# A change to a kernel

A Trainium2 kernel in raw Bass. Each change is traced through the code before it is run; then its result is given, and at the end why.

## The inputs

From the reference program:

~~~python
D_MODEL = 1024
BATCH = 1
SEQ = 512
DEPTH = 2
MLSTM_HEADS = 4
MLSTM_DH = 64
MLSTM_CHUNK = 64
CONV_K = 4
HGRN_HEADS = 4
HGRN_DK = 64
HGRN_DV = 64
HGRN_CHUNK = 32
SWA_Q_HEADS = 8
SWA_KV_HEADS = 2
SWA_DH = 64
WINDOW = 128
ROPE_THETA = 500000.0
ROT_DIM = SWA_DH // 4
D_FF = 4 * D_MODEL
PLE_DIM = 256
EPS = 1e-6
MLSTM_W = MLSTM_HEADS * MLSTM_DH
HGRN_KW = HGRN_HEADS * HGRN_DK
HGRN_VW = HGRN_HEADS * HGRN_DV
SWA_QW = SWA_Q_HEADS * SWA_DH
SWA_KVW = SWA_KV_HEADS * SWA_DH
MIX_W = MLSTM_W + HGRN_VW + SWA_QW
IN_SPLITS = (MLSTM_W, MLSTM_W, MLSTM_W, MLSTM_W, MLSTM_HEADS, MLSTM_HEADS,
             HGRN_KW, HGRN_KW, HGRN_VW, HGRN_VW, SWA_QW, SWA_KVW, SWA_KVW)
IN_W = 4 * MLSTM_W + 2 * MLSTM_HEADS + 2 * HGRN_KW + 2 * HGRN_VW + SWA_QW + 2 * SWA_KVW
N_MIXERS = 3
NORM_EPS = 1e-6
BLOCK = 128
NEG_INF = -1e30
SWA_HEADS = 16
SWA_KV_HEADS_2 = 4
SWA_HEAD_DIM = D_MODEL // SWA_HEADS
SWA_GROUP = SWA_HEADS // SWA_KV_HEADS_2
SWA_WINDOW = 128
RWKV_HEAD_DIM = 64
def setup_inputs(seed=0):
    out = dict(first_inputs(seed))
    for name, value in second_inputs(seed + 1).items():
        if name != "x":
            out[name + "_2"] = value
    return out
def setup_inputs(seed=0):
    import zlib
    import numpy as np
    out = dict(_drawn_inputs(seed))
    spreads = {}
    factors = {'mlstm_conv_b': 6.212,
     'mlstm_norm_g': 3.077,
     'hgrn_lb_logits': 8.0,
     'hgrn_norm_g': 2.853,
     'swa_q_norm_g': 8.0,
     'swa_k_norm_g': 8.0,
     'swa_sinks': 43.776,
     'ple_norm_g': 6.588,
     'ffn_conv_b_2': 5.32,
     'swa_q_gain_2': 8.0,
     'swa_k_gain_2': 8.0,
     'swa_sinks_2': 8.0,
     'rwkv_w1_2': 4.353,
     'rwkv_w2_2': 4.658,
     'rwkv_lnx_w_2': 4.765,
     'rwkv_lnx_b_2': 44.607}
    for name, (base, spread) in spreads.items():
        noise = np.random.default_rng([zlib.crc32(name.encode()), seed]).standard_normal(out[name].shape)
        drawn = base * np.exp(spread * noise) if base else spread * noise
        out[name] = jnp.asarray(drawn.astype(out[name].dtype))
    for name, factor in factors.items():
        out[name] = (out[name] * factor).astype(out[name].dtype)
    return out
~~~

## The kernel

This version passes the check below. Parts that the changes do not touch are left out, as marked.

~~~python
import math
from contextlib import ExitStack, contextmanager
import numpy as np
import concourse.bass as bass
from concourse import mybir
F32 = mybir.dt.float32
F32R = mybir.dt.float32r
I32 = mybir.dt.int32
ALU = mybir.AluOpType
ACT = mybir.ActivationFunctionType
AX_X = mybir.AxisListType.X
P = 128
# ... lines 13 to 30 left out
SPLIT = 2
# ... lines 32 to 110 left out
def stage(nc, name, *signals):
    with ExitStack() as held:
        sems, numbers = {}, []
        for signal in signals:
# ... lines 115 to 334 left out
class Tables:
    signals = ("r_steps", "r_angles", "r_acts", "r_tables")
# ... lines 337 to 383 left out
class Preparation:
    signals = ("p_biased", "a_squared", "a_sums", "a_root", "a_k_turned", "a_k_rows", "a_rot", "a_rstd", "a_scales", "a_spread", "a_normed",
# ... lines 386 to 388 left out
    def __init__(self, nc, m, f, scratch, tables=None):
# ... lines 390 to 394 left out
        if tables:
            self.signals += tables.signals
# ... lines 397 to 661 left out
class Attended:
    signals = ("q_bands_in", "r_tables", "b_squared", "b_k_sums", "b_sums", "b_k_root", "b_root", "b_k_turned",
# ... lines 664 to 802 left out
class SecondTable:
    signals = ("r_positions_in", "r_steps")
# ... lines 805 to 820 left out
def mixers(nc, m, f, dst, table=None):
    signals = ["a_parts", "a_scored", "a_max", "a_scaled_max", "a_neg", "a_sink", "a_exp", "a_den", "a_rec", "a_scaled", "a_turned", "a_pt", "a_summed",
# ... lines 823 to 827 left out
    if table:
        signals += table.signals
    with ExitStack() as tmp, stage(nc, f"mixers{f.layer}", *signals) as (block, s):
# ... lines 831 to 1258 left out
                for e in range(2):
                    lo = e * HD
                    mm = nc.tensor.matmul(m.ps[:, 4 + e, right(n)], f.y[lo:lo + HD, MK + pair, j * P:(j + 1) * P], f.y[lo:lo + HD, MQ + pair, right(n)],
                                          start=True, stop=True)
                mm.then_inc(s["c_scored"], 1)
            def outputs(n):
                pair, j = units[n]
                pe.wait_ge(s["c_weighted"], n + 1)
                if j == 0 and pair == 1:
                    pe.wait_ge(s["c_taken"], 2)
                    pe.wait_ge(s["c_den"], 2)
                for e in range(2):
                    mm = nc.tensor.matmul(m.ps[0:HD + 32, 6 + e, right(n)], f.memory[:, j, 2 * pair + e, :], weights[:, n % 2, e, right(n)],
                                          start=(j == 0), stop=(j == NT - 1), skip_group_check=True)
                mm.then_inc(s["c_summed"], 1)
            for n in range(U + 1):
                if n < U:
                    yield MEMORY + UNIT * n
                    spreads(n)
                    yield MEMORY + UNIT * n + 0.5
                    scores(n)
                if n >= 1:
                    yield MEMORY + UNIT * n + 1.5
                    outputs(n - 1)
            yield MEMORY + UNIT * U + 4
            pe.wait_ge(s["c_squared"], 2)
            pe.wait_ge(s["c_taken"], 4)
            for t in range(2):
                mm = nc.tensor.matmul(m.ps[:, 6, :], const("sums", t * P), c_squares[:, t, :], start=(t == 0), stop=(t == 1))
            mm.then_inc(s["c_sums"], 1)
            yield MEMORY + UNIT * U + 10
            pe.wait_ge(s["c_rstd"], 1)
            for t in range(2):
                nc.tensor.matmul(m.ps[:, 6 + t, :], const("back", t * P), den[:], start=True, stop=True).then_inc(s["c_back"], 1)
        @block.gpsimd
        def _(pool):
            gated_pool(pool)
        @block.scalar
        def _(act):
            weave(attention_act(act), gated_act(act), memory_act(act))
        @block.tensor
        def _(pe):
            weave(attention_pe(pe), gated_pe(pe), memory_pe(pe))
        @block.vector
        def _(dve):
            weave(attention_dve(dve), gated_dve(dve), memory_dve(dve), *([table.dve(dve, s)] if table else []))
        if table:
            @block.sync
            def _(sp):
                table.sp(sp, s)
BANKS = 6
LATE = 4
FIRST_SPLIT = 3
NORM_BANK, POST_BANK = 7, 6
class Linear:
    def __init__(self, weights, base, tiles, ks, rhs, arrived, parts=1, after_first=None, on_act=None, on_dve=None, on_pool=None, last=0, in_step=False, urgent=False):
        self.weights, self.base, self.tiles, self.ks, self.parts = weights, base, tiles, ks, parts
        self.rhs, self.arrived, self.after_first = rhs, arrived, after_first
        self.in_step, self.urgent = in_step, urgent
        self.on_act, self.on_dve, self.on_pool, self.last = on_act, on_dve, on_pool, last
        self.slot, self.place, self.banks = 0, [], BANKS
    def used(self, t):
        return self.slot + (t + 1) * self.parts
    def bank(self, t):
        return self.place[t] % self.banks
    def wait_free(self, eng, s, t):
        eng.wait_ge(s["bank_free"][self.bank(t)], self.place[t] // self.banks + 1)
class Small:
    def __init__(self, emit, on_act):
        self.emit, self.on_act, self.on_dve, self.on_pool, self.urgent = emit, on_act, None, None, False
        self.place, self.banks = [], BANKS
    bank, wait_free = Linear.bank, Linear.wait_free
class Weights:
    def __init__(self, nc, held, name, ks):
        def sb(what, shape, dtype):
            return held.enter_context(nc.sbuf_tensor(f"{name}_{what}", shape, dtype))
        self.ring = sb("ring", [P, RING, ks * P], F32)
        self.w_hi = sb("w_hi", [P, SPLIT, ks * P], F32R)
# ... lines 1337 to 1343 stand in the diff
        lin.slot, lin.banks = len(slots), banks
        for t in range(lin.tiles):
            lin.place.append(tiles)
            slots += [(lin, t, part) for part in range(lin.parts)]
            tiles += 1
            for small, u in behind.get((lin, t), ()):
                small.place.append(tiles)
                tiles += 1
    def steps(n):
        if n < 0:
            return
        lin, t, part = slots[n]
        if part == lin.parts - 1:
            yield lin, t
            yield from behind.get((lin, t), ())
            if t == lin.tiles - 1:
                for more in range(lin.last):
                    yield lin, lin.tiles + more
    def divided(n):
        todo = list(steps(n))
        first = 1 if todo and todo[0][0].urgent and todo[0][1] == todo[0][0].tiles - 1 else 0
        return todo[:first], todo[first:]
    with stage(nc, name, f"loaded*{RING}", "w_hi_ready", "w_lo_ready", "slots_used", "small_done", f"bank_free*{banks}", *signals) as (block, s):
        @block.sync
        def _(sp):
# ... lines 1369 to 1374 stand in the diff
                if sp_behind and part == lin.parts - 1 and (lin, t) in sp_behind:
                    sp_behind[lin, t](sp, s)
            if sp_last:
                sp_last(sp, s)
        @block.tensor
        def _(pe):
            for _ in range(warming):
                nc.tensor.matmul(m.ps[:, NORM_BANK, :], m.ones, m.c[:, 0:S], start=True, stop=True)
            def products(n, first, last):
                lin, t, part = slots[n]
                tile = lin.place[t]
                if first == 0:
                    if part == 0 and tile >= banks:
                        pe.wait_ge(s["bank_free"][tile % banks], tile // banks)
                    pe.wait_ge(s["w_lo_ready"], n + 1)
                into = m.ps[:, tile % banks, :]
                for k in range(first, last):
                    if t == 0:
                        lin.arrived(pe, s, part * lin.ks + k)
                    hi, lo = lin.rhs(part * lin.ks + k)
                    w_hi, w_lo = (x[:, n % SPLIT, k * P:(k + 1) * P] for x in (w.w_hi, w.w_lo))
                    ends = part == lin.parts - 1 and k == lin.ks - 1
                    nc.tensor.matmul(into, w_hi, hi, start=(part == 0 and k == 0), stop=False, skip_group_check=True)
                    nc.tensor.matmul(into, w_hi, lo, start=False, stop=False, skip_group_check=True)
                    mm = nc.tensor.matmul(into, w_lo, hi, start=False, stop=ends, skip_group_check=True)
                if last == lin.ks:
                    mm.then_inc(s["slots_used"], 1)
                    followed(lin, t, part)
            def followed(lin, t, part):
                if part == lin.parts - 1:
                    if lin.after_first and t in lin.after_first:
                        lin.after_first[t](pe, s)
                    for small, u in behind.get((lin, t), ()):
                        tile = small.place[u]
                        if tile >= banks:
                            pe.wait_ge(s["bank_free"][tile % banks], tile // banks)
                        small.emit(pe, s, u, m.ps[:, tile % banks, :]).then_inc(s["small_done"], 1)
            n = 0
            while n < len(slots):
                lin, t, part = slots[n]
                early = lin.ks - LATE
                if lin.in_step and t == 0:
                    for first, last in ((0, early), (early, lin.ks)):
                        products(n, first, last)
                        products(n + 1, first, last)
                    n += 2
                else:
                    products(n, 0, lin.ks)
                    n += 1
        @block.scalar
        def _(act):
            split = set()
            def rounded(n):
                if n not in split:
                    split.add(n)
                    width = slots[n][0].ks * P
                    act.wait_ge(s["loaded"][n % RING], 16 * (n // RING + 1))
                    if n >= SPLIT:
                        act.wait_ge(s["slots_used"], n - SPLIT + 1)
                    nc.scalar.activation(w.w_hi[:, n % SPLIT, 0:width], w.ring[:, n % RING, 0:width], ACT.Copy).then_inc(s["w_hi_ready"], 1)
            if act_first:
                act_first(act, s, rounded)
            for n in range(len(slots) + SPLIT):
                ahead, behind_split = divided(n - SPLIT)
                for lin, t in ahead:
                    lin.on_act(act, s, lin, t)
                if n < len(slots):
                    rounded(n)
                for lin, t in behind_split:
                    if lin.on_act:
                        lin.on_act(act, s, lin, t)
        @block.vector
        def _(dve):
            split = set()
            def rest(n):
                if n not in split:
                    split.add(n)
                    width = slots[n][0].ks * P
                    dve.wait_ge(s["w_hi_ready"], n + 1)
                    nc.vector.tensor_tensor(w.w_lo[:, n % SPLIT, 0:width], w.ring[:, n % RING, 0:width], w.w_hi[:, n % SPLIT, 0:width].bitcast(F32),
                                            ALU.subtract).then_inc(s["w_lo_ready"], 1)
            if dve_first:
                dve_first(dve, s, rest)
            for n in range(len(slots) + SPLIT):
                ahead, behind_split = divided(n - SPLIT)
# ... lines 1460 to 1467 left out
        def _(pool):
            if pool_first:
                pool_first(pool, s)
# ... lines 1471 to 1474 left out
class Normed:
    def __init__(self, nc, m, w, name, gain, hi, lo):
        self.nc, self.m, self.w, self.name, self.gain, self.hi, self.lo = nc, m, w, name, gain, hi, lo
        words = ("hi_ready", "lo_ready", "squared", "added", "summed", "root", "rstd")
        self.signals = tuple(f"{name}_{word}" for word in words)
# ... lines 1480 to 1521 left out
class Split:
    def __init__(self, nc, name, src, hi, lo):
        self.nc, self.name, self.src, self.hi, self.lo = nc, name, src, hi, lo
        self.signals = (f"{name}_hi_ready", f"{name}_lo_ready")
# ... lines 1526 to 1579 left out
def squared_relu_mlp(nc, m, a, layer, normed, then, hidden, post):
    half = FFT // 2
    sq = m.sq
    linears = []
    for n in range(2):
        def on_dve(dve, s, lin, t, n=n):
# ... lines 1586 to 1594 left out
            if n == 0:
                post.dve(dve, s, t)
        def on_act(act, s, lin, t, n=n):
# ... lines 1598 to 1600 left out
            if n == 0:
                post.act(act, s, t)
# ... lines 1603 to 1606 left out
        after = {0: post.sums} if n == 0 else None
        linears.append(Linear(a["w_up"], layer * FFT + n * half, half, DT, normed.rhs, normed.arrived, 1, after, on_act, on_dve, on_pool, last=1))
        source = Hidden(hidden.tile, half)
        source.arrived = hidden.arrived_from(n * half)
        linears.append(added_to_x(nc, m, a["w_down"], layer * (DT * 4) + n * (DT * 2), DT, source, then if n == 1 else None, parts=2))
    return linears
class PostNorm:
    def __init__(self, nc, m, e, square, squares, rstd, gain, normed):
        self.nc, self.m, self.e, self.square, self.squares, self.rstd, self.gain, self.normed = nc, m, e, square, squares, rstd, gain, normed
        self.signals = ("post_squared", "post_added", "post_summed", "post_root", "post_rstd", "post_scaled")
# ... lines 1617 to 1741 left out
MLP_SIGNALS = ("hid_in", "hid_hi", "hid_lo", "gate_ready", "gated", "gate_added", "biased")
def first_and_second_block(nc, m, a, y, tiles, more_tables, vec_swa):
    with ExitStack() as held:
        def sb(name, shape, dtype=F32):
            return held.enter_context(nc.sbuf_tensor(f"first_{name}", shape, dtype))
        vecs = sb("vec", [P, DEPTH, V1_W])
        m.sin = sb("sin", [P, S])
        m.cos = sb("cos", [P, S])
        m.masks = sb("masks", [P, MASKS_W])
        bands = sb("bands", [P, BANDS1_W])
        gates = sb("gates", [P, S])
        log_lb, log_1m = sb("log_lb", [P, DEPTH, 2]), sb("log_1m", [P, DEPTH, 2])
        scales, a_col, rot_q = sb("scales", [P, 2, NT, 8]), sb("a_col", [P, 4 * NT]), sb("rot_q", [P, P])
        def column(layer, name, n):
            return vecs[:, layer, V1[name]:V1[name] + n]
        def prepared(layer):
            return Mixed(nc, m, layer, vecs[:, layer, :], (log_lb[:, layer, :], log_1m[:, layer, :]), y, gates, bands, (scales[:], a_col[:], rot_q[:]))
        with ExitStack() as own:
            w = Weights(nc, own, "in", DT)
            more_whole, more = two_views(nc, own, "in_more", [P, 2 * DT + 9, S])
            normed = Normed(nc, m, w, "in_norm", column(0, "in_g", DT), more[:, 0:DT, :], more[:, DT:2 * DT, :])
            normed.wait_x = lambda eng, s, t: eng.wait_ge(s["x_in"][t], 16)
            normed.wait_ones = lambda eng, s: eng.wait_ge(s["consts_in"], 16)
            found = prepared(0)
            prep = Preparation(nc, m, found, more_whole[:, 2 * DT:, :], Tables(nc, m, vecs, log_lb, log_1m, more_whole[:, 2 * DT:, :]))
            x_act, x_dve = first_steps(normed)
            def act_first(act, s, split):
                for t in range(DT):
                    act.dma_start(m.x[:, t, :], a["x_t"][:, t, :]).then_inc(s["x_in"][t], 16)
                act.wait_ge(s["vec_in"], 16)
                x_act(act, s, split)
            def dve_first(dve, s, split):
                nc.vector.memset(m.eps[:], EPS)
                nc.vector.memset(m.one[:], 1.0)
                x_dve(dve, s, split)
            def pool_first(pool, s):
                for t in range(DT):
                    normed.pool(pool, s, t)
            def sp_first(sp, s):
                sp.dma_start(vecs[:, 0, :], a["vec1"][0]).then_inc(s["vec_in"], 16)
            def constants_in(sp, s):
                sp.dma_start(m.c[:], a["consts"]).then_inc(s["consts_in"], 16)
            def positions_in(sp, s):
                sp.dma_start(prep.tables.positions, a["positions"]).then_inc(s["positions_in"], 16)
                sp.dma_start(vecs[:, 1, :], a["vec1"][1]).then_inc(s["tables_in"], 16)
            later = [(m.masks[:], a["masks"]), (bands[:], a["bands1"]), *more_tables]
            def tables_in(sp, s):
                for dst, src in later:
                    sp.dma_start(dst, src).then_inc(s["tables_in"], 16)
            def sp_last(sp, s):
                sp.wait_ge(s["tables_in"], 16 * (len(later) + 1))
            linears = in_projection(nc, m, a, 0, normed, vecs[:, 0, :], y, gates[:], prep)
            chain(nc, "in", m, w, linears,
                  ("x_in*8", "vec_in", "consts_in", "positions_in", "tables_in", "biased", *normed.signals, *prep.signals),
                  act_first, dve_first, pool_first, sp_first, sp_last,
                  sp_behind={(linears[0], 0): constants_in, (linears[1], 0): positions_in, (linears[1], 4): tables_in})
        for layer in range(DEPTH):
            vec = vecs[:, layer, :]
            mixers(nc, m, found, m.h, SecondTable(nc, m, a) if layer == DEPTH - 1 else None)
            with ExitStack() as own:
                w = Weights(nc, own, f"mlp{layer}", DT)
                more_whole, more = two_views(nc, own, f"mlp{layer}_more", [P, 26, S])
                hidden = Hidden(lambda k: tiles[:, 16 + k, :] if k < 6 else more[:, k - 6, :], FFT // 2)
                mixed = Split(nc, "mixed", m.h, more[:, 0:DT, :], more[:, DT:2 * DT, :])
                pt = m.sq[:, 0:2, :]
                embedded = Split(nc, "embedded", pt, more[:, 16:18, :], more[:, 18:20, :])
                mlp_norm = Normed(nc, m, w, "mlp_norm", column(layer, "mlp_g", DT), tiles[:, 0:DT, :], tiles[:, DT:2 * DT, :])
                gate_norm = Normed(nc, m, w, "gate_norm", column(layer, "ple_g", DT), tiles[:, 0:DT, :], tiles[:, DT:2 * DT, :])
                post = PostNorm(nc, m, m.h, more_whole[:, 22:24, :], more_whole[:, 24, :], more_whole[:, 25, :], column(layer, "post_g", DT), mlp_norm)
                if layer == 0:
                    gain = column(1, "in_g", DT)
                else:
                    gain = m.token_gain
                    attended = Attended(nc, m, y, vec_swa)
                next_norm = Normed(nc, m, w, "next_norm", gain, more[:, 0:DT, :], more[:, DT:2 * DT, :])
                linears = [added_to_x(nc, m, a["w_out"], layer * DT, DT, mixed, mlp_norm), post.linear(a, layer, embedded),
                           *squared_relu_mlp(nc, m, a, layer, mlp_norm, gate_norm, hidden, post),
                           gated_embedding(nc, m, a, layer, gate_norm, m.h, next_norm, None if layer == 0 else attended)]
                if layer == 0:
                    found = prepared(1)
                    prep = Preparation(nc, m, found, more_whole[:, 2 * DT:2 * DT + 9, :])
                    linears += in_projection(nc, m, a, 1, next_norm, vecs[:, 1, :], y, gates[:], prep)
                    more_signals, sp_behind, banks = prep.signals, None, BANKS
                else:
# ... lines 1826 to 1837 stand in the diff
def conv_ffn(nc, m, a, vec, layer, normed, hidden, acc):
    sq = m.sq
    linears, at = [], 0
    for n, tiles in enumerate(FFN_PARTS):
        count = 2 * tiles
        def weight(tap, t, at=at):
            return vec[:, V2["conv_w"] + tap * 2 * GT + 2 * at + t:V2["conv_w"] + tap * 2 * GT + 2 * at + t + 1]
        def bias(t, at=at):
            return vec[:, V2["conv_b"] + 2 * at + t:V2["conv_b"] + 2 * at + t + 1]
        def on_dve(dve, s, lin, t, at=at, count=count, weight=weight, n=n):
            if n == 0 and t == 0:
                normed.invert(dve, s)
            if t < count:
                dve.wait_ge(s["slots_used"], lin.used(t))
                nc.vector.tensor_tensor(sq[:, t % 4, :], m.ps[:, lin.bank(t), :], m.rstd[:], ALU.mult).then_inc(s["bank_free"][lin.bank(t)], 1)
            if 2 <= t < 2 + count:
                j = t - 2
                dve.wait_ge(s["centred"], 2 * at + j + 1)
                nc.vector.scalar_tensor_tensor(out=acc[:, j % 4, 1:S], in0=sq[:, j % 4, 0:S - 1], scalar=weight(0, j), in1=acc[:, j % 4, 1:S],
                                               op0=ALU.mult, op1=ALU.add).then_inc(s["first_tap"], 1)
                dve.wait_ge(s["first_tap"], 2 * at + j + 1)
                nc.vector.scalar_tensor_tensor(out=acc[:, j % 4, 0:S - 1], in0=sq[:, j % 4, 1:S], scalar=weight(2, j), in1=acc[:, j % 4, 0:S - 1],
                                               op0=ALU.mult, op1=ALU.add).then_inc(s["taps"], 1)
            if t >= 4 and t % 2 == 0 and t < 4 + count:
                p = t // 2 - 2
                dve.wait_ge(s["taps"], 2 * at + 2 * p + 2)
                dve.wait_ge(s["gate_ready"], at + p + 1)
                if at + p >= 4:
                    dve.wait_ge(s["hid_lo"], at + p - 3)
                nc.vector.tensor_tensor(sq[:, 4 + p % 4, :], acc[:, 2 * p % 4, :], acc[:, (2 * p + 1) % 4, :], ALU.mult).then_inc(s["hid_in"], 1)
        def on_act(act, s, lin, t, at=at, count=count, weight=weight, bias=bias, n=n):
            if n == 0 and t == 0:
                normed.root(act, s)
            if 1 <= t < 1 + count:
                j = t - 1
                lin.wait_free(act, s, j)
                if 2 * at + j >= 4:
                    act.wait_ge(s["hid_in"], (2 * at + j) // 2 - 1)
                nc.scalar.activation(acc[:, j % 4, :], sq[:, j % 4, :], ACT.Identity, scale=weight(1, j), bias=bias(j)).then_inc(s["centred"], 1)
            if t >= 3 and t % 2 == 1 and t < 3 + count:
                p = (t - 3) // 2
                act.wait_ge(s["taps"], 2 * at + 2 * p + 1)
                nc.scalar.activation(acc[:, 2 * p % 4, :], acc[:, 2 * p % 4, :], ACT.Silu).then_inc(s["gate_ready"], 1)
            if t >= 5 and t % 2 == 1 and t < 5 + count:
                p = (t - 5) // 2
                act.wait_ge(s["hid_in"], at + p + 1)
                nc.scalar.activation(hidden.hi(p), sq[:, 4 + p % 4, :], ACT.Copy).then_inc(s["hid_hi"], 1)
        def on_pool(pool, s, lin, t, at=at, count=count):
            if t < count and t % 2 == 1:
                p = t // 2
                pool.wait_ge(s["hid_hi"], at + p + 1)
                nc.gpsimd.tensor_tensor(hidden.lo(p), sq[:, 4 + p % 4, :], hidden.hi(p).bitcast(F32), ALU.subtract).then_inc(s["hid_lo"], 1)
        linears.append(Linear(a["w_ffn_up"], layer * (2 * GT) + 2 * at, count, DT, normed.rhs, normed.arrived, 1, {0: normed.sums} if n == 0 else None,
                              on_act, on_dve, on_pool, last=4))
        source = Hidden(hidden.tile, hidden.count)
        source.arrived = hidden.arrived_from(at)
        linears.append(added_to_x(nc, m, a[f"w_ffn_down{n}"], layer * DT, tiles, source, in_step=True))
        at += tiles
    return linears
def out_and_ffn(nc, m, a, name, w_out, vec, layer, out_t=None, inputs=None):
    with ExitStack() as own:
        def sb(what, shape, dtype):
            return own.enter_context(nc.sbuf_tensor(f"{name}_{what}", shape, dtype))
        w = Weights(nc, own, name, max(FFN_PARTS))
        hid = sb("hid", [P, 2 * max(FFN_PARTS), S], F32R)
        parts = sb("x_parts", [P, 2 * DT, S], F32R)
        acc = sb("acc", [P, 4, S], F32)
        mixed = Split(nc, "mixed", m.h, hid[:, 0:DT, :], hid[:, DT:2 * DT, :])
        normed = Normed(nc, m, w, "ffn_norm", vec[:, V2["ch_g"]:V2["ch_g"] + DT], parts[:, 0:DT, :], parts[:, DT:2 * DT, :])
        hidden = Hidden(lambda k: hid[:, k, :], max(FFN_PARTS))
        linears = [added_to_x(nc, m, w_out, 0, DT, mixed, normed), *conv_ffn(nc, m, a, vec, layer, normed, hidden, acc)]
        signals = ["stored", *mixed.signals, *normed.signals, "hid_in", "hid_hi", "hid_lo", "centred", "first_tap", "taps", "gate_ready"]
        behind = None
        if inputs:
            wkv = WkvInputs(nc, m, a, w, own, inputs, hid, parts, acc)
            wkv.follow(linears[-1])
            linears += wkv.linears
            signals += wkv.signals
            behind = wkv.behind
        act_first, dve_first = first_steps(mixed)
        def sp_last(sp, s):
            for t in range(DT):
# ... lines 1920 to 1926 stand in the diff
    OUT = 4
    def __init__(self, nc, m, a, w, own, inputs, hid, parts, acc):
        self.nc, self.m, self.w, self.acc = nc, m, w, acc
        self.vec, gain, self.keep, self.x_kept = inputs
        self.gain = gain
        self.a = a
        self.low = own.enter_context(nc.sbuf_tensor("wkv_low", [P, S], F32))
        self.wide = own.enter_context(nc.sbuf_tensor("wkv_wide", [P, D], F32))
        self.first_mu = own.enter_context(nc.sbuf_tensor("wkv_first_mu", [P, 2, DT], F32))
        self.table = own.enter_context(nc.sbuf_tensor("wkv_table", [P, 1], F32))
        self.low_g = self.kept_h = w.square
        self.out = w.ring[:, :, DT * P:DT * P + S]
        self.tok = Normed(nc, m, w, "tok", gain, None, None)
        self.signals = ["tok_squared", "tok_added", "tok_summed", "tok_root", "tok_rstd", "mu_ready", "h_ready", "kept_ready", "near_ready", "edges_ready", "xx_ready",
                        "mixed", "mix_hi", "mix_lo", "low_ready", "low_hi", "low_lo", "wide_in", "x_saved",
                        f"kept*{self.OUT}"]
        first = [parts[:, k, :] for k in range(2 * DT)]
        second = [hid[:, k, :] for k in range(2 * DT)]
        third = [hid[:, 2 * DT + k, :] for k in range(DT)] + [m.x_parts[:, k, :] for k in range(DT)]
        self.homes = {"r": first, "w": second, "k": third, "a": first, "v": second, "g": third}
        self.order = ["r", "w", "k", "a", "v", "g"]
        self.mu = {"r": 0, "w": 1, "k": 2, "v": 3, "a": 4, "g": 5}
        low_g = first[0:2], first[2:4]
        r = self.product("r", a["w_r"], DT, R_, {t: [("w", 2 * t), ("w", 2 * t + 1)] if t < 4 else [("k", 2 * t - 8), ("k", 2 * t - 7)] for t in range(DT)})
        w1 = self.product("w", a["w_w1"], 1, None, {})
        k = self.product("k", a["w_k"], DT, K_, {t: [("a", 2 * t), ("a", 2 * t + 1)] if t < 4 else [("v", 2 * t - 8), ("v", 2 * t - 7)] for t in range(DT)})
        a1 = self.product("a", a["w_a1"], 1, None, {})
        v = self.product("v", a["w_v"], DT, V_, {t: [("g", 2 * t), ("g", 2 * t + 1)] if t < 4 else [] for t in range(DT)})
        g1 = self.product("g", a["w_g1"], 2, None, {})
        self.small_g = low_g
        g2 = Linear(a["w_g2"], 0, DT, 2, lambda j: (low_g[0][j], low_g[1][j]), lambda pe, s, j: pe.wait_ge(s["low_lo"], j + 1), 1, None, self.gate_taken, last=1)
        self.linears = [r, w1, k, a1, v, g1, g2]
        self.backs = [Small(self.back_emit(n), self.back_taken(n)) for n in range(2)]
        at = [0, 0, 2, 4, 6, 8, 10, 13, 16]
        self.behind = {(lin, t): [(self.backs[n], u) for u in range(at[t], at[t + 1])] for n, lin in enumerate((k, v)) for t in range(DT)}
        self.leaving = []
        for lin in (r, k, v, g2):
            for t in range(DT):
                self.leaving += [(lin, t), *self.behind.get((lin, t), ())]
        self.number = {tile: n for n, tile in enumerate(self.leaving)}
        self.whats = {r: R_, k: K_, v: V_, g2: G_}
    def input_number(self, which, k):
        return self.order.index(which) * DT + k
    def product(self, which, weights, tiles, what, next_inputs):
        home = self.homes[which]
        def arrived(pe, s, k):
            if which == "r" and k == 0:
                self.tok.sums(pe, s)
            pe.wait_ge(s["mix_lo"], self.input_number(which, k) + 1)
        def on_dve(dve, s, lin, t):
            if what is not None and t < DT:
                dve.wait_ge(s["slots_used"], lin.used(t))
                self.wait_out(dve, s, lin, t)
                self.nc.vector.tensor_copy(self.out[:, self.number[lin, t] % self.OUT, :], self.m.ps[:, lin.bank(t), :]).then_inc(s["bank_free"][lin.bank(t)], 1)
            for i, k in next_inputs.get(t, ()):
                self.mix(dve, s, i, k)
            if which == "g" and t >= 1:
                self.low_rest(dve, s, t - 1)
        def on_act(act, s, lin, t):
            for i, k in next_inputs.get(t, ()):
                self.mix_hi(act, s, i, k)
            if what is not None:
                self.store(act, s, self.number[lin, t] - 1)
            elif which in "wa":
                n = "wa".index(which)
                act.wait_ge(s["slots_used"], lin.used(t))
                if n == 1:
                    act.wait_ge(s["small_done"], 16)
                    self.nc.scalar.dma_start(self.wide[:], self.a["w_a2"]).then_inc(s["wide_in"], 16)
                func = ACT.Tanh if which == "w" else ACT.Copy
                self.nc.scalar.activation(self.low[:], self.m.ps[:, lin.bank(t), :], func).then_inc(s["bank_free"][lin.bank(t)], 1)
            elif t < 2:
                act.wait_ge(s["slots_used"], lin.used(t))
                self.nc.scalar.activation(self.low_g[:, t, :], self.m.ps[:, lin.bank(t), :], ACT.Sigmoid).then_inc(s["bank_free"][lin.bank(t)], 1)
                lin.wait_free(act, s, t)
                self.nc.scalar.activation(self.small_g[0][t], self.low_g[:, t, :], ACT.Copy).then_inc(s["low_hi"], 1)
        def on_pool(pool, s, lin, t):
            for i, k in next_inputs.get(t, ()):
                self.mix_lo(pool, s, i, k)
        return Linear(weights, 0, tiles, DT, lambda k: (home[k], home[DT + k]), arrived, 1, None, on_act, on_dve, on_pool, last=1 if which == "g" else 0,
                      in_step=which == "r")
    def low_rest(self, dve, s, t):
        dve.wait_ge(s["low_hi"], t + 1)
        self.nc.vector.tensor_tensor(self.small_g[1][t], self.low_g[:, t, :], self.small_g[0][t].bitcast(F32), ALU.subtract).then_inc(s["low_lo"], 1)
    def mix(self, dve, s, which, k):
        n = self.input_number(which, k)
        mu = self.vec[:, VR["mu"] + self.mu[which] * DT + k:VR["mu"] + self.mu[which] * DT + k + 1]
        dve.wait_ge(s["xx_ready"], k + 1)
        if n >= 4:
            dve.wait_ge(s["mix_lo"], n - 3)
        self.nc.vector.scalar_tensor_tensor(out=self.acc[:, n % 4, :], in0=self.m.sq[:, k, :], scalar=mu, in1=self.m.h[:, k, :],
                                            op0=ALU.mult, op1=ALU.add).then_inc(s["mixed"], 1)
    def mix_hi(self, act, s, which, k):
        n = self.input_number(which, k)
        act.wait_ge(s["mixed"], n + 1)
        self.nc.scalar.activation(self.homes[which][k], self.acc[:, n % 4, :], ACT.Copy).then_inc(s["mix_hi"], 1)
    def rest(self, engine, which, k):
        n = self.input_number(which, k)
        return engine.tensor_tensor(self.homes[which][DT + k], self.acc[:, n % 4, :], self.homes[which][k].bitcast(F32), ALU.subtract)
    def mix_lo(self, pool, s, which, k):
        pool.wait_ge(s["mix_hi"], self.input_number(which, k) + 1)
        if which == "k":
            pool.wait_ge(s["x_saved"], 16)
        self.rest(self.nc.gpsimd, which, k).then_inc(s["mix_lo"], 1)
    def back_emit(self, n):
        def emit(pe, s, u, into):
            lo = u % 2 * HD
            if u == 0:
                lin = self.linears[1 + 2 * n]
                lin.wait_free(pe, s, 0)
                pe.wait_ge(s["wide_in"], 16 * (n + 1))
            return self.nc.tensor.matmul(into, self.wide[lo:lo + HD, u // 2 * P:(u // 2 + 1) * P], self.low[lo:lo + HD, :], start=True, stop=True)
        return emit
    def back_taken(self, n):
        bias = (VR["w0"], VR["a0"])[n]
        def on_act(act, s, small, u):
            act.wait_ge(s["small_done"], 16 * n + u + 1)
            self.wait_out(act, s, small, u)
            at = bias + u % 2 * DT + u // 2
            number = self.number[small, u]
            self.nc.scalar.activation(self.out[:, number % self.OUT, :], self.m.ps[:, small.bank(u), :], ACT.Sigmoid,
                                      bias=self.vec[:, at:at + 1]).then_inc(s["bank_free"][small.bank(u)], 1)
            self.store(act, s, number - 1)
        return on_act
    def gate_taken(self, act, s, lin, t):
        if t < DT:
            act.wait_ge(s["slots_used"], lin.used(t))
            self.wait_out(act, s, lin, t)
            number = self.number[lin, t]
            self.nc.scalar.activation(self.out[:, number % self.OUT, :], self.m.ps[:, lin.bank(t), :], ACT.Copy).then_inc(s["bank_free"][lin.bank(t)], 1)
            self.store(act, s, number - 1)
        else:
            self.store(act, s, len(self.leaving) - 1)
    def wait_out(self, eng, s, lin, t):
        number = self.number[lin, t]
        if number >= self.OUT:
            eng.wait_ge(s["kept"][number % self.OUT], 16 * (number // self.OUT))
    def store(self, act, s, number):
        if number < 0:
            return
        lin, t = self.leaving[number]
        lin.wait_free(act, s, t)
        if lin in self.backs:
            home = self.keep[(SW, AA)[self.backs.index(lin)] + t % 2][t // 2]
# ... lines 2071 to 2077 stand in the diff
            sp.wait_ge(s["kept"][slot], 16 * len(range(slot, len(self.leaving), self.OUT)))
        sp.wait_ge(s["x_saved"], 16)
    def follow(self, down):
        nc, m, w, tok = self.nc, self.m, self.w, self.tok
        add_tile = down.on_dve
        mu = self.vec[:, VR["mu"]:VR["mu"] + DT]
        halved, kept = self.first_mu[:, 0, :], self.first_mu[:, 1, :]
        def on_act(act, s, lin, t):
            if t < DT:
                if t == DT - 1:
                    nc.scalar.activation(self.table[:], m.eps[:, 0:1], ACT.Sqrt)
                lin.wait_free(act, s, t)
                tok.square(act, s, t)
                return
            tok.root(act, s)
            nc.scalar.dma_start(self.x_kept, m.x[:]).then_inc(s["x_saved"], 16)
            act.wait_ge(s["mu_ready"], 2)
            for j in range(DT + 2):
                if j < DT:
                    act.wait_ge(s["h_ready"], j + 1)
                    if j >= 2:
                        act.wait_ge(s["mixed"], j - 1)
                    nc.scalar.activation(self.kept_h[:, j % 2, :], m.h[:, j, :], ACT.Copy, scale=kept[:, j:j + 1]).then_inc(s["kept_ready"], 1)
                    nc.scalar.activation(m.sq[:, j, 0:S:S - 1], m.h[:, j, 1:S - 1:S - 3], ACT.Copy).then_inc(s["edges_ready"], 1)
                if j >= 2:
                    self.mix_hi(act, s, "r", j - 2)
        def on_dve(dve, s, lin, t):
            if t < DT:
                add_tile(dve, s, lin, t)
                if t == 0:
                    nc.vector.tensor_scalar(halved, mu, 0.5, None, ALU.mult).then_inc(s["mu_ready"], 1)
                    nc.vector.tensor_scalar(kept, mu, -1.0, 1.0, ALU.mult, ALU.add).then_inc(s["mu_ready"], 1)
                return
            tok.invert(dve, s)
            dve.wait_ge(s["mu_ready"], 2)
            for j in range(DT + 2):
                if j < DT:
                    nc.vector.scalar_tensor_tensor(out=m.h[:, j, :], in0=m.x[:, j, :], scalar=self.gain[:, j:j + 1], in1=m.rstd[:],
                                                   op0=ALU.mult, op1=ALU.mult).then_inc(s["h_ready"], 1)
                if 1 <= j <= DT:
                    k = j - 1
                    dve.wait_ge(s["near_ready"], j)
                    dve.wait_ge(s["edges_ready"], j)
                    dve.wait_ge(s["kept_ready"], j)
                    if k >= 4:
                        dve.wait_ge(s["mix_lo"], k - 3)
                    nc.vector.scalar_tensor_tensor(out=self.acc[:, k % 4, :], in0=m.sq[:, k, :], scalar=halved[:, k:k + 1], in1=self.kept_h[:, k % 2, :],
                                                   op0=ALU.mult, op1=ALU.add).then_inc(s["mixed"], 1)
                if j >= 2:
                    dve.wait_ge(s["mix_hi"], j - 1)
                    self.rest(nc.vector, "r", j - 2).then_inc(s["mix_lo"], 1)
            for j in range(DT):
                dve.wait_ge(s["mixed"], j + 1)
                nc.vector.scalar_tensor_tensor(out=m.sq[:, j, :], in0=m.sq[:, j, :], scalar=0.5, in1=m.h[:, j, :],
                                               op0=ALU.mult, op1=ALU.subtract).then_inc(s["xx_ready"], 1)
        def on_pool(pool, s, lin, t):
            if t < DT:
                tok.pool(pool, s, t)
                return
            for j in range(DT):
                pool.wait_ge(s["h_ready"], j + 1)
                nc.gpsimd.tensor_tensor(m.sq[:, j, 1:S - 1], m.h[:, j, 0:S - 2], m.h[:, j, 2:S], ALU.add).then_inc(s["near_ready"], 1)
        down.on_act, down.on_dve, down.on_pool, down.last = on_act, on_dve, on_pool, 1
SUMMED, FRONT, MIDDLE, SEED, MERGE, APPLY = 0, 3, 19, 25, 29, 69
STEP_AT = {9: 1, 16: 2, 24: 3, 32: 4, 41: 5, 50: 6, 59: 7}
UPDATE_AT = {5: 0, 12: 1, 20: 2, 27: 3, 36: 4, 45: 5, 54: 6}
PARTS_AHEAD, PARTS_EARLY = 8, 6
def merge_order():
    order = []
    for level in range(RW_LEVELS):
        for tt in range(2):
            order.append((tt, level, False))
            if level:
                order.append((2 + tt, level - 1, True))
        for tt in range(2):
            order += [(tt, level, True), (2 + tt, level, False)]
    order += [(2, RW_LEVELS - 1, True), (3, RW_LEVELS - 1, True)]
    return [(MERGE + n, *block) for n, block in enumerate(order)]
def rwkv_heads(nc, m, a, vec, keep, x_kept):
# ... lines 2157 to 2850 left out
def third_block(nc, m, a, vec, mix, out_t):
    keep = [nc.dram_tensor(f"rwkv_keep{w}", (DT, P, S), F32).ap() for w in range(8)]
    x_kept = nc.dram_tensor("heads_x", (P, DT, S), F32).ap()
    out_and_ffn(nc, m, a, "ffn0", a["w_o_swa"], vec[:, 0, :], 0, inputs=(mix, vec[:, 1, V2["tok_g"]:V2["tok_g"] + DT], keep, x_kept))
# ... lines 2855 to 2997 left out
def kernel(**inputs):
# ... lines 2999 to 3002 left out
    for name, value in lay_out(inputs).items():
# ... lines 3004 to 3011 left out
~~~

## The check

Each version is built for the chip and then run in the instruction-level simulator with its race detector on. The run must end, and the outputs must be finite and agree with the reference within bounds. A version can fail by a data race, a semaphore race, a deadlock, NaN or inf, wrong values, a read of memory that it has not written, or a refusal by the build. The simulator fills memory that was never written with NaN and refuses most reads of bytes that still belong to an earlier tile. The race detector takes semaphore waits and drains, with what follows from them, as order. Queue order serves between TensorE's matmuls and transposes, except in the row-tile case below; on another engine it does not order a compute instruction's write after an earlier compute instruction's read, whatever the distance. It also counts as data races, when nothing orders them, two engines on one PSUM bank and 32-partition quadrant, reads included; two matmuls from different row tiles of one tiling mode into one bank and quadrant; and two Pool instructions in which different Q7 cores both read or both write the same 16 partitions, the cores being counted from each operand's start partition. A wait on an engine's compute instruction covers its earlier compute instructions. Most reads of SBUF or PSUM bytes last written under another tensor's name are refused, padding included.

## Change 1, to the kernel above

~~~diff
--- before.py
+++ after.py
@@ -1337,7 +1337,7 @@
         self.w_lo = sb("w_lo", [P, SPLIT, ks * P], F32R)
         self.square = sb("square", [P, 2, S], F32)
         self.squares = sb("squares", [P, S], F32)
-def chain(nc, name, m, w, linears, signals, act_first=None, dve_first=None, pool_first=None, sp_first=None, sp_last=None, behind=None, sp_behind=None, banks=BANKS, warming=0):
+def chain(nc, name, m, w, linears, signals, act_first=None, dve_first=None, pool_first=None, sp_first=None, sp_last=None, behind=None, sp_behind=None, banks=BANKS, warming=0, sp_second=None):
     slots, tiles = [], 0
     behind = behind or {}
     for lin in linears:
@@ -1369,6 +1369,8 @@
             if sp_first:
                 sp_first(sp, s)
             for n, (lin, t, part) in enumerate(slots):
+                if n == SPLIT and sp_second:
+                    sp_second(sp, s)
                 if n >= RING:
                     sp.wait_ge(s["w_lo_ready"], n - RING + 1)
                 sp.dma_start(w.ring[:, n % RING, 0:lin.ks * P], lin.weights[lin.base + t * lin.parts + part]).then_inc(s["loaded"][n % RING], 16)
@@ -1826,12 +1828,12 @@
                     gate = linears[-1]
                     linears.append(qkv_product(nc, m, a, next_norm, y, attended))
                     more_signals, sp_behind, banks = attended.signals, {(gate, 4): attended.tables_in(a, gate)}, BANKS - 1
-                def sp_first(sp, s):
+                def sp_second(sp, s):
                     sp.dma_start(pt, a["p_t"][layer]).then_inc(s["embedding_in"], 16)
                 embedded.wait_src = lambda eng, s: eng.wait_ge(s["embedding_in"], 16)
                 act_first, dve_first = first_steps(mixed, embedded)
                 chain(nc, f"mlp{layer}", m, w, linears, ("embedding_in", *mixed.signals, *embedded.signals, *mlp_norm.signals, *gate_norm.signals,
-                                                 *next_norm.signals, *post.signals, *MLP_SIGNALS, *more_signals), act_first, dve_first, sp_first=sp_first, sp_behind=sp_behind,
+                                                 *next_norm.signals, *post.signals, *MLP_SIGNALS, *more_signals), act_first, dve_first, sp_second=sp_second, sp_behind=sp_behind,
                       banks=banks, warming=5)
         band_attention(nc, "swa2", m, attended, m.h)
 FFN_PARTS = (12, 10)
@@ -1920,7 +1922,7 @@
                 linears[-1].wait_free(sp, s, t)
                 sp.dma_start(out_t[:, t, :], m.x[:, t, :]).then_inc(s["stored"], 16)
             sp.wait_ge(s["stored"], 16 * DT)
-        chain(nc, name, m, w, linears, signals, act_first, dve_first, sp_first=wkv.sp_first if inputs else None,
+        chain(nc, name, m, w, linears, signals, act_first, dve_first, sp_second=wkv.sp_second if inputs else None,
               sp_last=wkv.sp_last if inputs else sp_last, behind=behind, warming=5 if inputs else 4)
 R_, K_, V_, SW, AA, G_ = 0, 1, 2, 3, 5, 7
 class WkvInputs:
@@ -2071,7 +2073,7 @@
         else:
             home = self.keep[self.whats[lin]][t]
         self.nc.scalar.dma_start(home, self.out[:, number % self.OUT, :]).then_inc(s["kept"][number % self.OUT], 16)
-    def sp_first(self, sp, s):
+    def sp_second(self, sp, s):
         sp.dma_start(self.wide[:], self.a["w_w2"]).then_inc(s["wide_in"], 16)
     def sp_last(self, sp, s):
         for slot in range(self.OUT):
~~~

### Trace

1. The hunks, in order.
   - `chain` gains a last keyword, `sp_second=None`. `sp_first` stays.
   - The SP loop over `slots` calls `sp_second(sp, s)` when `n == SPLIT`, before that slot's wait and its `w.ring` load.
   - In `first_and_second_block` the load of `pt` (`m.sq[:, 0:2, :]`, semaphore `embedding_in`) is renamed and passed as `sp_second`.
   - In `out_and_ffn` the call passes `wkv.sp_second` when `inputs` is set, else None.
   - `WkvInputs.sp_first`, which loads `self.wide` and increments `wide_in`, is renamed `sp_second`.
   No shape, bank or allocation changes.

2. Is the call always reached? `SPLIT = 2`, so slot index 2 must exist. The mlp chain starts with the `w_out` product of DT tiles. D_MODEL 1024 over P 128 gives DT = 8, so at least 8 slots come before the others. The ffn0 chain likewise starts with DT tiles. `n` comes from `enumerate(slots)` and meets 2 exactly once. Each load is issued once per chain, with 16 increments as before. Closed.

3. Can SP block before `sp_second`, while ScalarE waits for the embedding? The order is now: load slot 0, load slot 1, `sp_second`, load slot 2, and so on. The only wait on that path is `if n >= RING: sp.wait_ge(s["w_lo_ready"], n - RING + 1)`. RING's definition is left out. However, `self.out = w.ring[:, :, DT * P:DT * P + S]` is indexed with `number % self.OUT` and `OUT = 4`, so the ring has at least four entries. Trips 0, 1 and 2 therefore have no wait.
   `sp_behind` could run a callback on trips 0 or 1. For layer 0 it is None, for layer 1 its key is `(gate, 4)`, far behind the first product, and ffn0 passes none. SP reaches the moved DMA with no condition.

4. ScalarE and VectorE start with `first_steps(mixed, embedded)`, whose body is left out. Whatever order it waits in among `loaded`, `w_hi_ready` and `embedding_in`, loads 0, 1, the embedding and load 2 are all issued without waiting. With RING at least 4, load 3 is too. Load 4 and later may wait for `w_lo_ready` 1 or more, as before, and the embedding is already issued by then. Could the moved DMA become part of a cycle? No, because nothing precedes it that waits.

5. Does `pt` lose an order? The reader still goes through `eng.wait_ge(s["embedding_in"], 16)`. The Trainium skill (DMA page) says that only the full 16 means all data has landed, and that placing both DMAs on the same queue or engine is not a substitute for waiting on the first one's semaphore. No reader relied on that queue order: ring reads wait for `loaded[n % RING]` and pt reads for `embedding_in`, separate semaphores with one DMA in flight on `embedding_in`. Later writers of `m.sq`, the MLP's among them, were ordered after the DMA through that semaphore or what follows from it. SP gained and lost no wait around the DMA, so these relations are the same.
   Accesses of `m.sq` in the preceding stage lie before the chain's stage, and SP's first two ring loads only come between. The stage body is left out, but both positions lie inside the same SP block.

6. Could the early ring loads, now ahead of the embedding, touch the same bytes? They write `w.ring[:, 0 or 1, 0:lin.ks * P]`, which is its own tensor. `pt` is in `m.sq` and `wide` is `wkv_wide`. All are disjoint.

7. The `wide` buffer: the first fill is now issued after loads 0 and 1 of ffn0. Its first reader, `back_emit(0)` at u = 0, waits `wide_in` for 16 * 1, beside tiles of k, well after the FFN. The second fill is issued by ScalarE in the "a" product after `act.wait_ge(s["small_done"], 16)`, the count at which all 16 first products are complete; the first of those had waited for `wide_in` 16. The second fill is therefore ordered after the first, and `wide_in` climbs 16, then 32. No wait can be met by a mixture: the value 16 comes only from the first fill. Closed by the `small_done` wait.

8. Names and closures. `sp_second` reads `layer` and `pt`, and `chain` runs inside the same loop trip, so both hold this layer's values. The first chain still passes `sp_first` positionally, and its place is unchanged because the new keyword stands last. With `inputs` None the conditional yields None without touching `wkv`. Printed lines leave no caller of `wkv.sp_first`; sections left out may call `chain`, whose old keywords all remain.

9. Weighed: the riskiest access is the embedding DMA into `m.sq[:, 0:2, :]`, moved behind two ring loads. The absence of any SP wait before trip 4, together with `embedded.wait_src`, closes it. Arithmetic is unchanged, so values should be too. The forecast is that the version passes, with the residue of doubt in the unprinted `first_steps` and `stage`.

Verdict before the run: it passes the check (chance of passing: 96 in 100).

### Result

The version passed the check. It also gave the right result on a Trainium2 chip.

## Why change 1 passed

A near version deadlocked:

~~~text
DeadlockException: Deadlock detected!
simulate(): machine quiescent with 42 timeline(s) still parked — deadlock:
  core 0 I-1049: parked on SemWait { wait: SyncWait { sync_type: semaphore, id: 154, ant_name: Some("in_w_hi_ready0"), wait_mode: sem_ge_imm, wait_value: Some(3), wait_reg: None }, receive_overhead_ns: 7 }
  core 0 I-1354: parked on SemWait { wait: SyncWait { sync_type: semaphore, id: 96, ant_name: Some("barrier_Pool_Activation_PE_DVE_SP_gather"), wait_mode: sem_ge_imm, wait_value: Some(4), wait_reg: None }, receive_overhead_ns: 8 }
[cut]
~~~

From that version to this one:

~~~diff
--- before.py
+++ after.py
@@ -1338,5 +1338,5 @@
         self.square = sb("square", [P, 2, S], F32)
         self.squares = sb("squares", [P, S], F32)
-def chain(nc, name, m, w, linears, signals, act_first=None, dve_first=None, pool_first=None, sp_first=None, sp_second=None, sp_last=None, behind=None, sp_behind=None, banks=BANKS, warming=0):
+def chain(nc, name, m, w, linears, signals, act_first=None, dve_first=None, pool_first=None, sp_first=None, sp_last=None, behind=None, sp_behind=None, banks=BANKS, warming=0, sp_second=None):
     slots, tiles = [], 0
     behind = behind or {}
~~~

The riskiest point is where `sp_second=None` stands in the signature of `chain`. The "in" call passes `act_first, dve_first, pool_first, sp_first, sp_last` by position and only `sp_behind` by name. With the new parameter last, `sp_last` still binds to `sp_last` and runs after the slot loop.

The near version put `sp_second` between `sp_first` and `sp_last`. The call's fifth callback then bound to `sp_second` and ran at `n == SPLIT`, before load 2. It executes `sp.wait_ge(s["tables_in"], 16 * (len(later) + 1))`, but of those increments, which come from `positions_in` and `tables_in`, the same SP queue issues those of `tables_in` later through `sp_behind`. SP therefore blocks before it issues load 2. ScalarE's `rounded(2)` lacks `loaded`, so the third `w_hi_ready` never comes.

The message shows I-1049 parked on `in_w_hi_ready0` for 3, the value of `dve.wait_ge(s["w_hi_ready"], n + 1)` at n = 2. VectorE as the waiter is likely, since no engine is named. The rule comes from the code: Python binds positional arguments by place.

The moved loads themselves are safe: no SP wait precedes them, and their readers wait on `embedding_in` and `wide_in`.

The trace in hindsight. Step 8 decides the case: "its place is unchanged because the new keyword stands last". It applies this to `sp_first` alone; the argument that the near version displaced is `sp_last`, which the trace does not mention in that call. Step 9 ranks the embedding DMA as riskiest, while the near run shows the signature to be the fragile place.

Steps 4, 5 and 9 left `first_steps` and `stage` open as unprinted; the pass settles them for this version in the simulator, and the result on the chip was right too. Step 3 inferred a ring of at least four from `self.OUT`, with RING unprinted.

To carry over. When a callback parameter is added to a helper such as `chain`, bind every positional argument of each printed call against the new signature. Then check whether a callback that moved to an earlier point waits for increments its own queue issues later.
